# A change to a kernel

A Trainium2 kernel in raw Bass. Each change is traced through the code before it is run; then its result is given, and at the end why.

## The inputs

From the reference program:

~~~python
D_MODEL = 1024
BATCH = 1
SEQ = 512
DEPTH = 2
N_A_LAYERS = DEPTH // 2
N_B_LAYERS = DEPTH - N_A_LAYERS
HEAD_DIM = 64
EPS = 1e-6
ROPE_THETA = 10000.0
MLSTM_HEADS = 4
MLSTM_DV = (3 * D_MODEL // 4) // MLSTM_HEADS
MLSTM_DQK = MLSTM_DV // 2
MLSTM_QK_W = MLSTM_HEADS * MLSTM_DQK
MLSTM_V_W = MLSTM_HEADS * MLSTM_DV
MLSTM_CHUNK = 64
GATE_SOFTCAP = 15.0
M_INIT = -1e30
SWA_Q_HEADS = (3 * D_MODEL // 4) // HEAD_DIM
SWA_KV_HEADS = 4
SWA_Q_W = SWA_Q_HEADS * HEAD_DIM
SWA_KV_W = SWA_KV_HEADS * HEAD_DIM
SWA_WINDOW = 128
MEM_TOKENS = 256
MEM_HEADS = 4
MEM_HEAD_DIM = (D_MODEL // 4) // MEM_HEADS
MEM_W = MEM_HEADS * MEM_HEAD_DIM
A_IN_W = 2 * MLSTM_QK_W + 2 * MLSTM_V_W + 2 * MLSTM_HEADS + MEM_W
B_IN_W = SWA_Q_W + MEM_W
MIX_W = MLSTM_V_W + MEM_W
D_FF = ((8 * D_MODEL // 3 + 255) // 256) * 256
CHUNK = 64
Q_BLOCK = 128
N_MIXERS = 2
HEAD_DIM_2 = 128
N_MEM = 256
MEM_WIDTH = MEM_HEADS * HEAD_DIM_2
MIX_WIDTH = 2 * D_MODEL
CONV_WIDTH = MIX_WIDTH - MEM_WIDTH
def setup_inputs(seed=0):
    out = dict(first_inputs(seed))
    for name, value in second_inputs(seed + 1).items():
        if name != "x":
            out[name + "_2"] = value
    return out
def setup_inputs(seed=0):
    import zlib
    import numpy as np
    out = dict(_drawn_inputs(seed))
    spreads = {}
    factors = {'sinks_b': 6.921,
     'mem_ln_g_2': 7.032,
     'mem_ln_b_2': 8.0,
     'a_conv_b_2': 8.0,
     'a_ln_g_2': 6.067,
     'a_ln_b_2': 8.0,
     'a_post_b_2': 3.908,
     'b_w_mkv_2': 4.938,
     'b_post_b_2': 5.681}
    for name, (base, spread) in spreads.items():
        noise = np.random.default_rng([zlib.crc32(name.encode()), seed]).standard_normal(out[name].shape)
        drawn = base * np.exp(spread * noise) if base else spread * noise
        out[name] = __import__('jax').numpy.asarray(drawn.astype(out[name].dtype))
    for name, factor in factors.items():
        out[name] = (out[name] * factor).astype(out[name].dtype)
    return out
~~~

## The kernel

This version passes the check below. Parts that the changes do not touch are left out, as marked.

~~~python
import math
import numpy as np
import concourse.bass as bass
from concourse import mybir
F32 = mybir.dt.float32
F32R = mybir.dt.float32r
I32 = mybir.dt.int32
ALU = mybir.AluOpType
AF = mybir.ActivationFunctionType
AX = mybir.AxisListType
P = 128
D = 1024
KB = D // P
SEQ = 512
NT = SEQ // P
MEMT = 2
MEM = MEMT * P
# ... lines 18 to 21 left out
LH, LQK, LV = 4, 96, 192
A_IN = 2 * LH * LQK + 2 * LH * LV + 2 * LH + 256
A_CHUNK = A_IN // 6
# ... lines 25 to 29 left out
SH, SKV, HD = 12, 4, 64
DFF = 2816
FB = DFF // P
CONVW, TAPS = 1536, 31
CB = CONVW // P
AH = 12
# ... lines 36 to 39 left out
GC_MEM, GC_LNG, GC_LNB = (0, 8), 16, 24
# ... lines 41 to 53 left out
K_ID, K_ONE = 0, 128
K_BLOCK = 256
K_TRI, K_SWA, K_CAUS, K_INV = K_BLOCK, K_BLOCK + 128, K_BLOCK + 384, K_BLOCK + 896
K_END_1 = K_INV + 32
K_ADM, K_DIST, K_SLOPE = K_BLOCK, K_BLOCK + 512, K_BLOCK + 1024
N_CONST = K_SLOPE + AH
# ... lines 60 to 97 left out
U = {key: at for at, key in enumerate(ORDERED)}
# ... lines 99 to 109 left out
    def mark(self, *event, by=1):
        self.n += by
        if event:
            assert event not in self.table, event
            self.table[event] = self.name, self.n
        return self.sem, by
    def so_far(self):
        return self.name, self.n
# ... lines 118 to 120 left out
    def wait_ge(self, name, value):
        if value > self.covered.get(name, 0):
            self.covered[name] = value
            self.engine.wait_ge(self.tallies[name].sem, value)
# ... lines 125 to 127 left out
def staggered(count, delays):
    return [[(s, step - delays[s]) for s in reversed(range(len(delays))) if 0 <= step - delays[s] < count]
            for step in range(count + delays[-1])]
Y_ORDER = [*range(AH, MIXB), *range(AH)]
def build(nc, x_in, mem_in, mem2_in, pos_in, cols_in, rows_in, const_in, weights_in, out, known):
# ... lines 133 to 137 left out
    def after(*event):
        return known["events"][event] if known else ("loaded", 1)
# ... lines 140 to 146 left out
    T, A, V, G = tally("group_full"), tally("act_done"), tally("dve_done"), tally("pool_done")
    PE, ACT, DVE, POOL, SP = (Waits(e, tallies) for e in (pe, act, dve, pool, sp))
    mem_park = nc.dram_tensor("mem_park", (2, P, 2048), F32, kind="Internal").ap()
    at = [16512]
    def place(name, shape, dtype=F32, offset=None):
        size = 4 * int(np.prod(shape[1:]))
        if offset is None:
            offset, at[0] = at[0], at[0] + (size + 31) // 32 * 32
        return nc.alloc_sbuf_tensor_at(name, shape, dtype, offset=offset)
    const = place("const", [P, N_CONST])
# ... lines 157 to 159 left out
    small = place("small", [P, 256])
# ... lines 161 to 165 left out
    small_rows = place("small_rows", [P, 32])
    x_res = place("x_res", [P, NT, D])
    x_base = at[0]
    XH = place("XH", [P, KB, SEQ], F32R)
    XL = place("XL", [P, KB, SEQ], F32R)
# ... lines 171 to 173 left out
    big = at[0]
    BIG = (229344 - big) // 32 * 32
    assert BIG >= 2 * FB * SEQ * 4 + 4096, BIG
    S_buf = [place(f"S{j}", [P, SEQ], offset=x_base + 2048 * j) for j in range(4)]
    T_buf = [place(f"T{j}", [P, SEQ], offset=x_base + 8192 + 2048 * j) for j in range(4)]
# ... lines 179 to 192 left out
    mix_ffn = [[const[:, K_CAUS:K_CAUS + 512], place("mix_ffn0", [P, 512], offset=big + 94336)[:, :],
# ... lines 194 to 197 left out
    mem_kv1 = [place("mem_kv1_0", [P, 2, 2, 256], offset=big + 41088),
               place("mem_kv1_1", [P, 2, 2, 256], offset=big + 90240)]
    m2_parts = [place(f"m2_{part}", [P, KB, MEM], F32R, offset=o) for part, o in (("high", big + 16384), ("low", big + 77952))]
    scr2 = [place(f"scr2_{j}", [P, MEM], offset=big + 86144 + 1024 * j) for j in range(2)]
    m2_keys = place("m2_keys", [P, 1024], offset=big + 40960)
    m2_values = place("m2_values", [P, 1024], offset=big + 86144)
    mem_tok = [place("mem_tok0", [P, MEMT, D], offset=big + 57344), place("mem_tok1", [P, MEMT, D], offset=big + 77952)]
    pos = place("pos", [P, NT], I32, offset=big + 36864)
# ... lines 206 to 211 stand in the diff
    kT = place("kT", [P, 2, SEQ], offset=big + 24576)
    kT_swapped = place("kT_swapped", [P, 2, SEQ], offset=big + 28672)
    qT = place("qT", [P, KB, SEQ], offset=big + 45184)
    Y = place("Y", [P, MIXB, SEQ], offset=big)
# ... lines 216 to 244 left out
    S_dsa = [place(f"Sd{j}", [P, SEQ], offset=o) for j, o in enumerate(
        (misc + 20480, misc + 22528, misc + 24576, row_at + 6144))]
    T_dsa = [place(f"Td{j}", [P, SEQ], offset=row_at + 2048 * j) for j in range(3)]
    silu = [row_b[:, 0:512], row_b[:, 512:1024]]
    bank = [nc.alloc_psum_tensor(f"bank{b}", [P, SEQ], F32) for b in range(8)]
    ident = const[:, K_ID:K_ID + P]
# ... lines 251 to 256 stand in the diff
    def take_bank(ring, *group):
        first, count = {"product": (0, 4), "spare": (4, 4), "all": (0, 8), "beside": (0, 2), "six": (2, 6), "five": (3, 5), "third": (2, 1), "fourth": (3, 1), "jobs": (6, 2), "sums": (7, 1)}[ring]
        b = first + turn.get(ring, 0) % count
        turn[ring] = turn.get(ring, 0) + 1
        if b in held:
            PE.wait_ge(*after("emptied", *held[b]))
        held[b] = group
        banks_of[group] = b
        return bank[b]
    def bank_of(*group):
        return bank[known["banks"][group] if known else 0]
    split, lowered, lowered_pool = [0], [0], [U[A_SLOTS[2]]]
    def load_units_sp():
        for u in range(2, N_UNITS):
# ... lines 271 to 273 left out
            SP.wait_ge("split_lo", u - 1)
# ... lines 275 to 283 left out
    def split_act():
# ... lines 285 to 291 left out
        for q, (s, gain) in enumerate(blocks):
            act.activation(WH[j][:, s], RAW[j][:, s], AF.Copy, scale=gain).then_inc(
                *(hi.mark() if q == len(blocks) - 1 else A.mark("block", u, q)))
        if not blocks:
            act.activation(WH[j][:, :], RAW[j][:, :], AF.Copy).then_inc(*hi.mark())
    def lower_pool():
# ... lines 298 to 300 left out
        pool.tensor_tensor(WL[j][:, :], RAW[j][:, :], WH[j][:, :].bitcast(F32), ALU.subtract).then_inc(*lo.mark())
    def lower_dve(between=()):
# ... lines 303 to 307 left out
        for q, (s, gain) in enumerate(blocks):
            last = q == len(blocks) - 1
# ... lines 310 to 319 left out
    def split_quarter_act(q):
# ... lines 321 to 325 left out
        last = q == 3
# ... lines 327 to 329 left out
    def lower_quarter_dve(q):
        u, j = lowered[0], lowered[0] % 2
        s = slice(q * UNIT // 4, (q + 1) * UNIT // 4)
        last = q == 3
# ... lines 334 to 341 left out
        pe.matmul(ps, ah, bh, start=first, stop=False)
        pe.matmul(ps, ah, bl, start=False, stop=False)
        return pe.matmul(ps, al, bh, start=False, stop=last)
    FEATURE_STEPS = 18
    def feature_step_pe(k, u, n=SEQ, widths=(P, P), first=0, source=None, half=None,
# ... lines 347 to 351 left out
        if k == 0:
            PE.wait_ge("split_lo", u + 1)
        elif k <= 2 * KB:
# ... lines 355 to 362 left out
            if kb == KB - 1 and half != 0:
                mm.then_inc(*(used if c else T).mark("full", u, c))
# ... lines 365 to 367 left out
    def chunk_tile_pe(u, group, t, k0, n, k_blocks, tokens, per_unit=4, first=0, ring="product", last=False):
        ks, j = range(k0, min(k0 + per_unit, k_blocks)), u % 2
        if k0 == 0:
            take_bank(ring, *group, t)
        ps = bank[banks_of[(*group, t)]]
        for kb in ks:
            th, tl, k = tokens(kb)
            tt = slice(first + t * P, first + (t + 1) * P)
            s = slice((kb - k0) * n, (kb - k0 + 1) * n)
            mm = three_passes(ps[:, 0:n], th[:, k, tt], tl[:, k, tt], WH[j][:, s], WL[j][:, s],
                              kb == 0, kb == k_blocks - 1)
        if ks[-1] == k_blocks - 1:
            mm.then_inc(*(used if last else T).mark("full", *group, t))
        elif last:
            mm.then_inc(*used.mark())
    def chunk_unit_pe(u, group, k0, n, k_blocks, tiles, tokens, per_unit=4, first=0, ready=None, ring="product"):
        PE.wait_ge("split_lo", u + 1)
        if ready is not None:
            PE.wait_ge(*after(*ready, min(k0 + per_unit, k_blocks) - 1))
        for t in range(tiles):
            chunk_tile_pe(u, group, t, k0, n, k_blocks, tokens, per_unit, first, ring, t == tiles - 1)
    TAIL = [(0, 0), (1, 0), (0, 1), (1, 1), (2, 0), (3, 0), (2, 1), (3, 1)]
    def chunk_pe(u, group, n, k_blocks, tiles, tokens, per_unit=4, first=0, ready=None):
        for i, k0 in enumerate(range(0, k_blocks, per_unit)):
# ... lines 392 to 397 stand in the diff
        return Y_high, Y_low, kb
    def from_h(kb):
        return HH, HL, kb
    def chunk_out_act(group, tiles, dst, sums=None, units=1):
        for _ in range(units - 1):
            split_act()
        for t in range(tiles):
            ACT.wait_ge(*after("full", *group, t))
            ps = bank_of(*group, t)[:, 0:dst(t).shape[-1]] if known else bank[0]
            if sums is None:
                act.activation(dst(t), ps, AF.Copy).then_inc(*A.mark("emptied", *group, t))
            else:
                act.activation(dst(t), ps, AF.Copy).then_inc(*A.mark())
                ACT.wait_ge(*A.so_far())
                act.activation(ps, ps, AF.Square, scale=1.0 / 32, accum_out=sums(t)).then_inc(
# ... lines 413 to 417 left out
    def first_loads_sp():
# ... lines 419 to 423 left out
        sp.dma_start(const[:, 0:K_BLOCK], const_in[:, 0:K_BLOCK]).then_inc(*loaded_first.mark(by=16))
# ... lines 425 to 429 left out
        sp.dma_start(const[:, K_BLOCK:K_END_1], const_in[:, K_BLOCK:K_END_1]).then_inc(*loaded.mark(by=16))
        sp.dma_start(cols[:, 0:GC_MIXPRE[0]], cols_in[:, 0:GC_MIXPRE[0]]).then_inc(*loaded.mark(by=16))
        sp.dma_start(pos[:, :], pos_in).then_inc(*loaded.mark("constants", by=16))
    def first_loads_pool():
# ... lines 434 to 437 left out
        pool.dma_start(small_rows[:, 0:2 * LH + SH],
                       rows_in[R_GATE:N_ROWS].rearrange("(a n) -> a n", a=1).partition_broadcast(P)
                       ).then_inc(*pooled.mark("small_rows", by=16))
# ... lines 441 to 444 left out
    def root_pool(v, eps, name):
        pool.tensor_tensor(v, v, eps[:, 0:v.shape[-1]] if known else eps, ALU.add).then_inc(*G.mark())
# ... lines 447 to 456 left out
    def turn_tile_pe(name, src, t, ring="spare", halves=range(2)):
# ... lines 458 to 463 left out
    def parts_of_tile_act(name, t, high=None, halves=range(2)):
        high = XH if high is None else high
# ... lines 466 to 470 left out
    def parts_of_tile_dve(name, t, parts=None, halves=range(2)):
        high, low = parts or (XH, XL)
# ... lines 473 to 483 left out
    def mix_squares_act(group, c, t, mix):
        ACT.wait_ge(*after("full", *group, t))
        act.activation(mix(t), bank_of(*group, t)[:, :], AF.Square, scale=1.0 / 32,
                       accum_out=mix_squares[:, c + 2 * t:c + 2 * t + 1]).then_inc(*A.mark("mix_squared", *group, t))
# ... lines 488 to 507 left out
    def tail_pe(name, group, u, k0, k_blocks, tokens, pre):
        for t, b in TAIL:
            if t == 0:
                PE.wait_ge("split_lo", u + b + 1)
            if (t, b) == (3, 1):
                turn_normed_pe(name, 0, pre)
            chunk_tile_pe(u + b, group, t, k0 + 4 * b, 512, k_blocks, tokens, last=t == NT - 1)
        turn_normed_pe(name, 1, pre)
# ... lines 516 to 633 left out
        for kb in range(KB):
# ... lines 635 to 639 left out
        for kb in range(KB):
# ... lines 641 to 661 left out
        for layer in range(2):
# ... lines 663 to 669 left out
        for layer in range(2):
# ... lines 671 to 725 left out
        for kind, shift in ((1, 0.0), (0, 0.25)):
# ... lines 727 to 745 left out
        for kind in (1, 0):
# ... lines 747 to 909 left out
        ps = take_bank("spare", "log_sums")
# ... lines 911 to 922 left out
        act.activation(gates, gates, AF.Tanh, scale=1.0 / SOFTCAP).then_inc(*A.mark())
# ... lines 924 to 926 left out
        act.activation(nlf, e_f, AF.Ln, bias=1.0).then_inc(*A.mark("log_forget"))
# ... lines 928 to 949 left out
    FIRST_JOBS = [(kind, 4 * t + h) for t in range(NT) for kind, h in
                  (("lstm", 0), ("lstm", 1), ("lstm", 2), ("mem", 0), ("mem", 1), ("lstm", 3), ("mem", 2), ("mem", 3))]
    FIRST_PE = staggered(len(FIRST_JOBS), (0, 1, 3, 5))
# ... lines 953 to 956 left out
    def S_of(i, w, layer=0):
        return (S_buf if layer else S_lstm)[i % 4][:, 0:w]
    def T_of(i, w, layer=0):
        ring = T_buf if layer else T_lstm
        return ring[i % len(ring)][:, 0:w]
    def turned(i):
        kind, k = FIRST_JOBS[i]
        return (("turn", "lstm", k), ("lstm_out", k)) if kind == "lstm" else (("turn", "mem", 0, k), ("mem_out", 0, k))
    def last_columns_pe(t, b, q):
        u, kb = U["in_a", 2 * LAST + b], 4 * b + q
# ... lines 967 to 970 left out
        s, tt = slice(q * A_CHUNK, (q + 1) * A_CHUNK), slice(t * P, (t + 1) * P)
        mm = three_passes(bank[banks_of["in_a", LAST, t]][:, 0:A_CHUNK], XH[:, kb, tt], XL[:, kb, tt], WH[u % 2][:, s],
                          WL[u % 2][:, s], kb == 0, kb == KB - 1)
# ... lines 974 to 977 left out
    FIRST_FILL = {first + q: (what, t, b, q) for first, what, t, b in (
# ... lines 979 to 983 left out
        u, kb = U["out", 0, b], 4 * b + q
# ... lines 985 to 989 left out
        s, tt = slice(q * 512, (q + 1) * 512), slice(t * P, (t + 1) * P)
# ... lines 991 to 1045 left out
        turn_tile_pe(("mixed", 0), mixed, t, ring, [half])
    def turn_scores_pe(name, S, w, ring="all"):
        ps = take_bank(ring, "turn", *name)
        for c in range(w // P):
            mm = pe.transpose(ps[:, c * P:(c + 1) * P], S[:, c * P:(c + 1) * P], ident)
        mm.then_inc(*T.mark("full", "turn", *name))
    def turn_scores_act(name, dst, w):
        ACT.wait_ge(*after("full", "turn", *name))
        act.activation(dst, bank_of("turn", *name)[:, 0:w], AF.Copy).then_inc(*A.mark("emptied", "turn", *name))
    def mlstm_act():
        in_a_tile_act(LAST, 0)
        for n in range(max(max(TURN_STEPS), len(FIRST_ACT)) + 1):
            for stage, i in FIRST_ACT[n] if n < len(FIRST_ACT) else []:
                kind, j = FIRST_JOBS[i]
# ... lines 1060 to 1071 left out
                else:
                    ACT.wait_ge(*after("full", "lstm_out", j))
                    ACT.wait_ge(*after("lstm_recip", j))
                    act.activation(mixed[:, t, h * LV:(h + 1) * LV], bank_of("lstm_out", j)[:, 0:LV], AF.Copy,
                                   scale=stat(4, i)).then_inc(*A.mark("emptied", "lstm_out", j))
# ... lines 1077 to 1084 left out
                parts_of_tile_act(("mixed", 0), t, halves=[half])
    def mlstm_dve():
        DVE.wait_ge(*after("emptied", "qk", 2 * LH - 1))
        for n in range(max(max(TURN_STEPS) + 1, len(FIRST_DVE)) + 1):
            for stage, i in FIRST_DVE[n] if n < len(FIRST_DVE) else []:
                kind, j = FIRST_JOBS[i]
# ... lines 1091 to 1123 left out
                parts_of_tile_dve(("mixed", 0), t, halves=[half])
    MEM_JOBS = [(t, h) for t in range(NT) for h in range(4)]
    def memory_job_pe(stage, i, k, layer, qb, ring):
        t, h = MEM_JOBS[k]
        if stage == 0:
            r = slice(64 * (h % 2), 64 * (h % 2) + 64)
            ps = take_bank(ring, "mem", layer, k)
            pe.matmul(ps[:, 0:MEM], qb(h // 2)[r, t * P:(t + 1) * P], mem_kv1[layer][r, 0, h // 2, :], start=True,
                      stop=True).then_inc(*T.mark("full", "mem", layer, k))
        elif stage == 2:
            PE.wait_ge(*after("mem_recip", layer, k))
            turn_scores_pe(("mem", layer, k), S_of(i, MEM, layer), MEM, ring)
        elif stage == 3:
            PE.wait_ge(*after("emptied", "turn", "mem", layer, k))
            ps = take_bank(ring, "mem_out", layer, k)
            for c in range(MEMT):
                mm = pe.matmul(ps[:, 0:64], T_of(i, SEQ, layer)[:, c * P:(c + 1) * P],
                               mem_kv1[layer][:, 1, c, h * 64:(h + 1) * 64], start=c == 0, stop=c == MEMT - 1)
            mm.then_inc(*T.mark("full", "mem_out", layer, k))
    def memory_job_act(stage, i, k, layer, turned_before=()):
        if stage == 0:
            ACT.wait_ge(*after("mem_max", layer, k))
            if turned_before:
                ACT.wait_ge(*after("full", *turned_before))
            act.activation(S_of(i, MEM, layer), bank_of("mem", layer, k)[:, 0:MEM], AF.Exp, bias=stat(1, i), scale=HD ** -0.5,
                           accum_out=stat(2, i)).then_inc(*A.mark("emptied", "mem", layer, k))
        elif stage == 2:
            turn_scores_act(("mem", layer, k), T_of(i, MEM, layer), MEM)
    def memory_job_dve(stage, i, k, layer):
        t, h = MEM_JOBS[k]
        if stage == 0:
            DVE.wait_ge(*after("full", "mem", layer, k))
            dve.tensor_reduce(stat(0, i), bank_of("mem", layer, k)[:, 0:MEM], AX.X, ALU.max).then_inc(*V.mark())
            DVE.wait_ge(*V.so_far())
            dve.tensor_scalar(stat(1, i), stat(0, i), -HD ** -0.5, None, ALU.mult).then_inc(*V.mark("mem_max", layer, k))
        elif stage == 1:
            DVE.wait_ge(*after("emptied", "mem", layer, k))
            dve.reciprocal(stat(4, i), stat(2, i)).then_inc(*V.mark("mem_recip", layer, k))
        elif stage == 3:
            DVE.wait_ge(*after("full", "mem_out", layer, k))
            dve.tensor_scalar(mixed[:, t, 768 + h * 64:832 + h * 64], bank_of("mem_out", layer, k)[:, 0:64], stat(4, i),
                              None, ALU.mult).then_inc(*V.mark("emptied", "mem_out", layer, k))
    head_squares = small[:, 64:80]
    def head_square_act(j):
# ... lines 1168 to 1171 left out
        act.activation(squares_junk[j % 2][:, :], mixed[:, t, h * LV:(h + 1) * LV], AF.Square, scale=LV ** -0.5,
                       accum_out=head_squares[:, j:j + 1]).then_inc(*A.mark("head_squared", j))
    def head_norm_pool():
        for j in range(LH * NT):
            mean_square = head_squares[:, j:j + 1]
            POOL.wait_ge(*after("head_squared", j))
            pool.tensor_scalar(mean_square, mean_square, EPS, None, ALU.add).then_inc(*G.mark())
            POOL.wait_ge(*G.so_far())
            pool.tensor_tensor(mean_square, mean_square, minus_half[:, 0:1], ALU.pow).then_inc(*G.mark("head_root", j))
    def head_norm_dve(j):
        t, h = divmod(j, LH)
        s = slice(h * LV, (h + 1) * LV)
        DVE.wait_ge(*after("head_root", j))
        DVE.wait_ge(*after("head_factor", t))
        dve.scalar_tensor_tensor(out=mixed[:, t, s], in0=mixed[:, t, s], scalar=head_squares[:, j:j + 1],
                                 in1=proj[:, t, COL_O + h * LV:COL_O + (h + 1) * LV], op0=ALU.mult,
                                 op1=ALU.mult).then_inc(*V.mark("head_normed", j))
    def mlstm_pool():
        POOL.wait_ge(*after("m1_squares"))
        load_row_pool("b", R_MLSTM, "mlstm", LH * LV)
# ... lines 1192 to 1240 stand in the diff
            mix_scaled_dve(("out", layer, 0), 0, t, out_mix)
        lower_dve()
        tail_dve(("n1", layer), ("out", layer, 1), (out_mix, last_mix), True)
    def out_first_pool(layer):
        tail_pool(("n1", layer), True)
    def feed_forward_pe(layer):
# ... lines 1247 to 1249 left out
        chunk_pe(U["ffn_out", layer, 0], ("ffn_out", layer, 0), 512, FB, NT, from_h)
        for i in range(4):
            chunk_unit_pe(U["ffn_out", layer, 6 + i], ("ffn_out", layer, 1), 4 * i, 512, FB, NT, from_h)
        tail_pe(("n2", layer), ("ffn_out", layer, 1), U["ffn_out", layer, 10], 16, FB, from_h, False)
    def feed_forward_act(layer):
        if layer:
            ACT.wait_ge(*after("park", 1, "keys"))
        for i in range(FB):
# ... lines 1258 to 1263 left out
            act.activation(HH[:, i, :], silu[i % 2], AF.Copy).then_inc(*A.mark("hidden_high", layer, i))
# ... lines 1265 to 1272 left out
    def feed_forward_dve(layer):
        if layer:
            DVE.wait_ge(*after("park", 1, "values"))
        for i in range(FB):
# ... lines 1277 to 1279 left out
            dve.tensor_tensor(silu[i % 2], silu[i % 2], bank_of(u, 1)[:, :], ALU.mult).then_inc(*V.mark("emptied", u, 1))
            DVE.wait_ge(*after("hidden_high", layer, i))
            dve.tensor_tensor(HL[:, i, :], silu[i % 2], HH[:, i, :].bitcast(F32), ALU.subtract).then_inc(
# ... lines 1283 to 1325 left out
    def turn_all_pe(name, src, blocks, ring="spare"):
# ... lines 1327 to 1335 left out
    def in_b_act():
        for first in range(0, NT, 2):
            for t in range(first, first + 2):
                ACT.wait_ge(*after("full", "kv", t))
                ACT.wait_ge(*after("root", "x", *N2, t))
                act.activation(kv_tok[:, t, :], bank_of("kv", t)[:, :], AF.Copy, scale=x_root[:, t:t + 1]).then_inc(
                    *A.mark("emptied", "kv", t))
            split_act()
        for c in range(2):
# ... lines 1345 to 1350 left out
            for t in range(NT):
                ACT.wait_ge(*after("full", "q", c, t))
                act.activation(q_tok[:, t, 512 * c:512 * c + 512], bank_of("q", c, t)[:, :], AF.Copy,
                               scale=x_root[:, t:t + 1]).then_inc(*A.mark("emptied", "q", c, t))
# ... lines 1355 to 1372 left out
    def rotate_dve(buf, heads, group, first, name, tiles=range(NT), scratch=0):
        n = heads * 32
        for t in tiles:
            DVE.wait_ge(*after("emptied", *group, t))
            v4 = buf[:, t, first * HD:(first + heads) * HD].rearrange("p (h two f) -> p h two f", two=2, f=32)
            x1, x2 = v4[:, :, 0, :], v4[:, :, 1, :]
            cos = rotary[:, 0, t, :].rearrange("p (a f) -> p a f", a=1).to_broadcast([P, heads, 32])
            sin = rotary[:, 1, t, :].rearrange("p (a f) -> p a f", a=1).to_broadcast([P, heads, 32])
            s1 = qT[:, scratch, 0:n].rearrange("p (h f) -> p h f", f=32)
            s2 = qT[:, scratch + 1, 0:n].rearrange("p (h f) -> p h f", f=32)
            dve.tensor_tensor(s1, x1, sin, ALU.mult).then_inc(*V.mark())
            dve.tensor_tensor(s2, x2, sin, ALU.mult).then_inc(*V.mark())
            DVE.wait_ge(*V.so_far())
            dve.tensor_tensor(x1, x1, cos, ALU.mult).then_inc(*V.mark())
            dve.tensor_tensor(x2, x2, cos, ALU.mult).then_inc(*V.mark())
            DVE.wait_ge(*V.so_far())
            dve.tensor_tensor(x1, x1, s2, ALU.subtract).then_inc(*V.mark())
# ... lines 1390 to 1400 stand in the diff
    BESIDE = [(layer, unit, k) for layer in range(2) for unit in range(4)
              for k in range(FEATURE_STEPS if unit < 2 else VALUE_STEPS)]
    QUARTERS = {1 + 2 * q: q for q in range(4)}
    for e, (layer, unit, k) in enumerate(BESIDE):
# ... lines 1405 to 1414 stand in the diff
            return
        layer, unit, k = BESIDE[e]
        u = U["mem2_kv", layer, unit]
        if unit < 2:
            feature_step_pe(k, u, n=MEM, source=m2_parts, ring="beside")
        elif k % 2 == 0:
            t, q, (high, low) = k // KB, k % KB // 2, m2_parts
            kb, s = 4 * (unit - 2) + q, slice(512 * q, 512 * q + 512)
            if k == 0:
                PE.wait_ge("split_lo", u + 1)
            if kb == 0:
                take_bank("beside", "mem2_v", layer, t)
            mm = three_passes(bank[banks_of["mem2_v", layer, t]][:, :], high[:, kb, t * P:(t + 1) * P],
                              low[:, kb, t * P:(t + 1) * P], WH[u % 2][:, s], WL[u % 2][:, s], kb == 0, kb == KB - 1)
            if kb == KB - 1:
                mm.then_inc(*(used if t == MEMT - 1 else T).mark("full", "mem2_v", layer, t))
            elif (t, q) == (MEMT - 1, 3):
                mm.then_inc(*used.mark())
    def beside_act(e):
# ... lines 1434 to 1437 left out
        layer, unit, k = BESIDE[e]
        u = U["mem2_kv", layer, unit]
        if unit < 2 and k in (KB, FEATURE_STEPS - 1):
# ... lines 1441 to 1444 left out
            act.activation(m2_keys[:, MEM * (2 * unit + c):MEM * (2 * unit + c + 1)], bank_of(u, c)[:, 0:MEM],
                           AF.Copy).then_inc(*A.mark("emptied", u, c))
        elif unit == 3 and k % KB == KB - 1:
# ... lines 1448 to 1451 left out
            act.activation(m2_values[:, 512 * t:512 * t + 512], bank_of("mem2_v", layer, t)[:, :], AF.Copy).then_inc(
# ... lines 1453 to 1457 left out
        for layer in range(2):
# ... lines 1459 to 1462 left out
    def sliding_pe():
        for t in range(NT):
            PE.wait_ge(*after("emptied", "q", 1, t))
        turn_all_pe("qT", q_tok, EARLY_BLOCKS[4:])
# ... lines 1467 to 1500 stand in the diff
            return
        t, h = SWA[i - 16]
        g, w = h // 3, band(t)
        r = slice(64 * (h % 2), 64 * (h % 2) + 64)
        keys = kT if h % 2 == g % 2 else kT_swapped
        if (t, h) == (0, 2 * LATE_BLOCKS[0]):
            PE.wait_ge(*after("emptied", "qT", LATE_BLOCKS[-1]))
# ... lines 1508 to 1562 stand in the diff
        memory2_pool()
        park_pool()
    JOB_DELAYS = (1, 3, 4, 5)
    def job_steps(count):
        steps = []
        for step in range(count + 6):
            now = [(s, step - 1 - d) for s, d in ((3, 5), (2, 4), (1, 3), (0, 1)) if 0 <= step - 1 - d < count]
            query = 0 <= step < count
            steps += [now] + ([] if len(now) == 4 and query else [[]])
        return steps
    ATT_SCALE = P ** -0.5
    def second_memory_job(layer, t, h, S_ring, T_ring, i):
        kv = kv2[layer]
        return dict(query=Y[:, AH + h, t * P:(t + 1) * P], keys=kv[:, h * MEM:(h + 1) * MEM], width=MEM,
                    value=lambda c: kv[:, 1024 + 512 * c + h * P:1024 + 512 * c + (h + 1) * P], S=S_ring[i % len(S_ring)],
                    T=T_ring[i % len(T_ring)], out=Y[:, AH + h, t * P:(t + 1) * P], bias=None, rings=(len(S_ring), len(T_ring)))
    def job_pe(stage, name, i, job, ring="spare"):
        w = job["width"]
        if stage == 0:
            ps = take_bank(ring, name, i)
            pe.matmul(ps[:, 0:w], job["query"], job["keys"], start=True, stop=True).then_inc(*T.mark("full", name, i))
        elif stage == 2:
# ... lines 1585 to 1588 left out
            mm.then_inc(*T.mark("full", "turn", name, i))
        elif stage == 3:
            PE.wait_ge(*after("emptied", "turn", name, i))
# ... lines 1592 to 1595 left out
            mm.then_inc(*T.mark("full", "out", name, i))
    def job_act(stage, name, i, job):
        w = job["width"]
        S = job["S"][:, 0:w]
        if stage == 0:
            ACT.wait_ge(*after("job_max", name, i))
            if job["bias"] is None:
                if i >= job["rings"][0]:
                    ACT.wait_ge(*after("full", "turn", name, i - job["rings"][0]))
                act.activation(S, bank_of(name, i)[:, 0:w], AF.Exp, bias=stat(1, i), scale=ATT_SCALE,
                               accum_out=stat(2, i)).then_inc(*A.mark("emptied", name, i))
            else:
                act.activation(S, S, AF.Exp, bias=stat(1, i), accum_out=stat(2, i)).then_inc(*A.mark("exp", name, i))
        elif stage == 1 and name == "mem_a":
            ACT.wait_ge(*after("reciprocal", name, i))
# ... lines 1611 to 1620 left out
    def job_dve(stage, name, i, job):
        w = job["width"]
        S = job["S"][:, 0:w]
# ... lines 1624 to 1632 left out
            dve.tensor_scalar(stat(1, i), stat(0, i), -ATT_SCALE if job["bias"] is None else -1.0, None, ALU.mult).then_inc(
                *V.mark("job_max", name, i))
# ... lines 1635 to 1645 left out
            dve.scalar_tensor_tensor(out=job["S"][:, 0:job["width"]], in0=dist, scalar=slope, in1=chosen, op0=ALU.mult,
                                     op1=ALU.add).then_inc(*V.mark("bias", name, i))
# ... lines 1648 to 1670 left out
    def back_tail_pe(name, tokens, ring, between=()):
# ... lines 1672 to 1833 left out
        for step, now in enumerate(staggered(CB, (0, 2, 3))):
# ... lines 1835 to 1856 left out
        dve.tensor_tensor(conv_in[c][:, PAD:PAD + SEQ], glu_buffer(c), bank_of(u, 0)[:, :], ALU.mult).then_inc(*V.mark("emptied", u, 0))
    def tap_dve(c, k):
        so_far, source = bank[4 + c % 2][:, :], conv_in[c][:, k:k + SEQ]
# ... lines 1860 to 1866 left out
        out, event = (Y[:, c, :], ("convolved", c)) if k == TAPS - 1 else (so_far, ("tap", c, k))
# ... lines 1868 to 1913 left out
        for step, now in enumerate(staggered(CB, (0, 2, 3))):
# ... lines 1915 to 1988 left out
        ps = take_bank("spare", "wi")
# ... lines 1990 to 1993 left out
        ps = take_bank("spare", "values")
# ... lines 1995 to 2070 left out
        steps = FEATURE_STEPS * len(select_units(t))
# ... lines 2072 to 2079 left out
        for event in (("emptied", "values"), ("emptied", "wi"), ("ki_twice",)):
# ... lines 2081 to 2117 left out
    def sparse_jobs():
        jobs = []
        for i in range(4):
            for g in range(3):
                h = 3 * i + g
                for t in range(NT):
                    w, n = (t + 1) * P, 16 * i + 5 * g + t
                    jobs.append(dict(head=h, query=Y[:, h, t * P:(t + 1) * P], keys=dkT[:, 0:w], width=w, value=lambda c: d_val[:, c, :],
                                     S=S_dsa[n % 4], T=T_dsa[n % 3], out=Y[:, h, t * P:(t + 1) * P], rings=(4, 3),
                                     bias=(const[:, K_DIST + 512 - w:K_DIST + 512], const[:, K_SLOPE + h:K_SLOPE + h + 1],
# ... lines 2128 to 2131 left out
    B_JOBS = job_steps(64)
# ... lines 2133 to 2135 left out
    def gate_steps(lag):
        at = {}
        for h in range(AH):
            last = 16 * (h // 3) + 5 * (h % 3) + NT - 1
            step = next(n for n, now in enumerate(B_JOBS) if (3, last) in now) + lag
# ... lines 2141 to 2146 left out
        for event in (("sel", NT - 1), ("kv2", 1), ("emptied", U["b_mem_q", 1], 1)):
# ... lines 2148 to 2218 left out
        for step in staggered(len(GATED_LATE), (0, 1)):
# ... lines 2220 to 2247 left out
    def program_pe():
        in_a_pe()
        mlstm_pe()
        out_first_pe(0)
# ... lines 2252 to 2258 stand in the diff
        select_pe()
        gate_b_pe()
        last_pe()
    def program_act():
# ... lines 2263 to 2337 left out
    for layer in range(2):
        feature_blocks([("mem_kv", layer, 0)], a["w_mem_kv"][layer], run(0, 2))
        token_chunks([("mem_kv", layer, 1)], a["w_mem_kv"][layer][:, 256:], 256, per_unit=8)
    for layer, w in enumerate((a["a_w_mkv_2"][0], a["b_w_mkv_2"][0])):
# ... lines 2342 to 2347 left out
    for layer in range(2):
# ... lines 2349 to 2399 left out
~~~

## The check

Each version is built for the chip and then run in the instruction-level simulator with its race detector on. The run must end, and the outputs must be finite and agree with the reference within bounds. A version can fail by a data race, a semaphore race, a deadlock, NaN or inf, wrong values, a read of memory that it has not written, or a refusal by the build. The simulator fills memory that was never written with NaN and refuses most reads of bytes that still belong to an earlier tile.

## Change 1, to the kernel above

~~~diff
--- before.py
+++ after.py
@@ -206,6 +206,7 @@
     qkT = place("qkT", [P, 2 * LH, SEQ], offset=big + 45184)
     mixed = place("mixed", [P, NT, D], offset=big + 61568)
     m1_parts = [place(f"m1_{part}", [P, KB, MEM], F32R, offset=big + o) for part, o in (("high", 65536), ("low", 73728))]
+    mixed_high = place("mixed_high", [P, KB, SEQ], F32R, offset=big + 61568)
     mqT = place("mqT", [P, 2, SEQ], offset=big + 77952)
     q_tok = place("q_tok", [P, NT, D], offset=big)
     kv_tok = place("kv_tok", [P, NT, 2 * SKV * HD], offset=big + 32768)
@@ -251,6 +252,8 @@
     ones = const[:, K_ONE:K_ONE + P]
     def col(base, k):
         return cols[:, base + k:base + k + 1]
+    def stat_pair(kind, p):
+        return small[:, 16 + 8 * kind + 2 * (p % 4):18 + 8 * kind + 2 * (p % 4)]
     def stat(kind, i):
         return small[:, 16 + 8 * kind + i % 8:17 + 8 * kind + i % 8]
     turn, held = {}, {}
@@ -392,6 +395,8 @@
             chunk_unit_pe(u + i, group, k0, n, k_blocks, tiles, tokens, per_unit, first, ready)
     def from_x(kb):
         return XH, XL, kb
+    def from_mixed(kb):
+        return mixed_high, XL, kb
     def from_y(kb):
         return Y_high, Y_low, Y_ORDER[kb]
     def from_blocks(kb):
@@ -1192,49 +1197,33 @@
         POOL.wait_ge(*after("m1_squared"))
         load_row_pool("a", R_MIXPOST[0], "mix_post0")
         head_norm_pool()
-    def turn_mixed_pe(layer, ready):
-        for event in ready:
-            PE.wait_ge(*after(*event))
-        for kb in range(KB):
-            ps = take_bank("spare", "mixed", layer, kb)
+    LATE_TILE = [(0, 1), (1, 1), (3, 0), (2, 1), (3, 1)]
+    def out_tile_pe(t, b):
+        if t == 0:
+            PE.wait_ge("split_lo", U["out", 1, b] + 1)
+        PE.wait_ge(*after("emptied", "slide_out", last_pair(t)))
+        chunk_tile_pe(U["out", 1, b], ("out", 1, 0), t, 4 * b, 512, KB, from_mixed,
+                      ring=("beside", "beside", "third", "fourth")[t], last=t == NT - 1)
+    def out_first_pe(layer):
+        if layer:
+            out_tile_pe(3, 0)
             for t in range(NT):
-                mm = pe.transpose(ps[:, t * P:(t + 1) * P], mixed[:, t, kb * P:(kb + 1) * P], ident)
-            mm.then_inc(*T.mark("full", "mixed", layer, kb))
-    def turn_mixed_act(layer):
-        for kb in range(KB):
-            ACT.wait_ge(*after("full", "mixed", layer, kb))
-            act.activation(XH[:, kb, :], bank_of("mixed", layer, kb)[:, :], AF.Copy).then_inc(*A.mark("high", "mixed", layer, kb))
-    def turn_mixed_dve(layer):
-        for kb in range(KB):
-            DVE.wait_ge(*after("high", "mixed", layer, kb))
-            dve.scalar_tensor_tensor(out=XL[:, kb, :], in0=bank_of("mixed", layer, kb)[:, :], scalar=1.0,
-                                     in1=XH[:, kb, :].bitcast(F32), op0=ALU.mult, op1=ALU.subtract).then_inc(
-                *V.mark("emptied", "mixed", layer, kb))
-    LATE_TILE = [(0, 1), (1, 1), (3, 0), (2, 1), (3, 1)]
-    def out_first_pe(layer, ready=()):
-        if layer:
-            turn_mixed_pe(layer, ready)
-            PE.wait_ge(*after("emptied", "mixed", layer, KB - 1))
-            chunk_pe(U["out", layer, 0], ("out", layer, 0), 512, KB, NT, from_x)
+                out_tile_pe(t, 1)
         else:
             PE.wait_ge("split_lo", U["out", 0, 1] + 1)
             for t, b in LATE_TILE:
                 PE.wait_ge(*after("emptied", "mixed", 0, t, 1))
                 chunk_tile_pe(U["out", 0, b], ("out", 0, 0), t, 4 * b, 512, KB, from_x, ring="fourth",
                               last=t == NT - 1)
-        tail_pe(("n1", layer), ("out", layer, 1), U["out", layer, 2], 0, KB, from_x, True)
+        tail_pe(("n1", layer), ("out", layer, 1), U["out", layer, 2], 0, KB, from_mixed if layer else from_x, True)
         head_pe(("n1", layer), U["ffn_in", layer, 0], True)
     def out_first_act(layer):
-        if layer:
-            turn_mixed_act(layer)
         split_act()
         for t in range(NT):
             mix_squares_act(("out", layer, 0), 0, t, out_mix)
         split_act()
         tail_act(("n1", layer), ("out", layer, 1), True)
     def out_first_dve(layer):
-        if layer:
-            turn_mixed_dve(layer)
         lower_dve()
         DVE.wait_ge(*after("row", f"mix_post{layer}"))
         for t in range(NT):
@@ -1390,11 +1379,10 @@
             dve.tensor_tensor(x2, x2, s1, ALU.add).then_inc(*(V.mark("rotated", name) if t == NT - 1 else V.mark()))
             DVE.wait_ge(*V.so_far())
     SWA = [(t, h) for t in range(NT) for h in range(SH)]
-    SLIDE_ORDER = staggered(16 + len(SWA), (0, 2, 3, 5))
-    EARLY_BLOCKS, LATE_BLOCKS, LATE_STEP = (0, 1, 2, 3, 6, 7), (4, 5), 15
-    SLIDE_PE = [[(stage, i) for stage, i in step if stage or i % 2 == 0] for step in SLIDE_ORDER]
-    def slide_name(i):
-        return ("mem", 1, i) if i < 16 else ("swa", i - 16)
+    PAIRS = 8 + len(SWA) // 2
+    TURN_LAG, VALUE_LAG, PART_LAG = 2, 3, 4
+    SLIDE_STEPS = PAIRS + PART_LAG
+    EARLY_BLOCKS, LATE_BLOCKS, LATE_STEP = (0, 1, 2, 3, 6, 7), (4, 5), 8
     def band(t):
         return P if t == 0 else 2 * P
     VALUE_STEPS = 2 * KB
@@ -1405,10 +1393,10 @@
         if k == (FEATURE_STEPS if unit < 2 else VALUE_STEPS) - 1:
             for q in range(4):
                 QUARTERS[e + 1 + 2 * q] = q
-    BESIDE_LAGS = 2, 3
+    BESIDE_LAGS = 1, 2
     BESIDE_ENTRIES = max(QUARTERS) + 1
     def beside(n, lag=0):
-        steps, n = len(SLIDE_ORDER) - BESIDE_LAGS[1], n - lag
+        steps, n = PAIRS + 1, n - lag
         return range(BESIDE_ENTRIES * n // steps, BESIDE_ENTRIES * (n + 1) // steps) if 0 <= n < steps else []
     def beside_pe(e):
         if e >= len(BESIDE):
@@ -1467,34 +1455,58 @@
         PE.wait_ge(*after("emptied", "qT", EARLY_BLOCKS[-1]))
         PE.wait_ge(*after("swapped", 1, 1))
         PE.wait_ge(*after("low", "m2", KB - 1))
-        for n, step in enumerate(SLIDE_PE):
+        for n in range(SLIDE_STEPS):
             if n == LATE_STEP:
                 PE.wait_ge(*after("rotated", ("q", 1)))
                 turn_all_pe("qT", q_tok, LATE_BLOCKS, "six")
+            step = [(stage, n - lag) for stage, lag in ((2, VALUE_LAG), (1, TURN_LAG), (0, 0)) if 0 <= n - lag < PAIRS]
             other = beside(n)
             for stream, k in woven(len(step), len(other)):
                 if stream == 1:
                     beside_pe(other[k])
                     continue
-                stage, i = step[k]
+                stage, p = step[k]
                 if stage == 0:
-                    slide_scores_pe(i)
-                    slide_scores_pe(i + 1)
-                elif i < 16:
-                    memory_job_pe(stage, i, i, 1, None, "six")
-                elif stage == 2:
-                    PE.wait_ge(*after("swa_recip", i - 16))
-                    turn_scores_pe(("swa", i - 16), S_of(i, SEQ, 1), band(SWA[i - 16][0]), "six")
-                elif stage == 3:
-                    t, h = SWA[i - 16]
-                    PE.wait_ge(*after("emptied", "turn", "swa", i - 16))
-                    ps = take_bank("six", "swa_out", i - 16)
-                    n_keys = band(t) // P
-                    for c in range(n_keys):
-                        mm = pe.matmul(ps[:, 0:HD], T_of(i, SEQ, 1)[:, c * P:(c + 1) * P],
-                                       kv_tok[:, t - n_keys + 1 + c, 256 + h // 3 * HD:256 + (h // 3 + 1) * HD],
-                                       start=c == 0, stop=c == n_keys - 1)
-                    mm.then_inc(*T.mark("full", "swa_out", i - 16))
+                    slide_scores_pe(2 * p)
+                    slide_scores_pe(2 * p + 1)
+                elif stage == 1:
+                    slide_turn_pe(p)
+                else:
+                    slide_values_pe(p)
+            if n >= PAIRS and n < PAIRS + 3:
+                out_tile_pe(n - PAIRS, 0)
+    def slide_width(p):
+        return MEM if p < 8 else band(SWA[2 * p - 16][0])
+    def slide_scores_of(i):
+        w = slide_width(i // 2)
+        return S_buf[i // 2 % 4][:, w * (i % 2):w * (i % 2) + w]
+    def slide_value(i, c):
+        if i < 16:
+            h = MEM_JOBS[i][1]
+            return mem_kv1[1][:, 1, c, h * HD:(h + 1) * HD]
+        t, h = SWA[i - 16]
+        return kv_tok[:, t - band(t) // P + 1 + c, 256 + h // 3 * HD:256 + (h // 3 + 1) * HD]
+    def pair_place(p):
+        t, h = MEM_JOBS[2 * p] if p < 8 else SWA[2 * p - 16]
+        return (6 if p < 8 else 0) + h // 2, slice(t * P, (t + 1) * P)
+    def last_pair(t):
+        return 8 + SH // 2 * (t + 1) - 1
+    def slide_turn_pe(p):
+        PE.wait_ge(*after("slide_scaled", p))
+        ps = take_bank("six", "slide_turn", p)
+        for c in range(2 * slide_width(p) // P):
+            mm = pe.transpose(ps[:, c * P:(c + 1) * P], S_buf[p % 4][:, c * P:(c + 1) * P], ident)
+        mm.then_inc(*T.mark("full", "slide_turn", p))
+    def slide_values_pe(p):
+        PE.wait_ge(*after("emptied", "slide_turn", p))
+        ps = take_bank("six", "slide_out", p)
+        n = slide_width(p) // P
+        for c in range(n):
+            for i in range(2):
+                mm = pe.matmul(ps[HD * i:HD * i + HD, 0:P], slide_value(2 * p + i, c),
+                               T_buf[p % 4][:, (n * i + c) * P:(n * i + c + 1) * P], start=c == 0, stop=c == n - 1)
+                if c == n - 1:
+                    mm.then_inc(*(T.mark("full", "slide_out", p) if i else T.mark()))
     def slide_scores_pe(i):
         if i < 16:
             memory_job_pe(0, i, i, 1, lambda c: qT[:, 6 + c, :], "six")
@@ -1508,55 +1520,91 @@
         ps = take_bank("six", "swa", i - 16)
         pe.matmul(ps[:, 0:w], qT[r, h // 2, t * P:(t + 1) * P], keys[r, g // 2, (t + 1) * P - w:(t + 1) * P],
                   start=True, stop=True).then_inc(*T.mark("full", "swa", i - 16))
+    def slide_turn_act(p):
+        w = 2 * slide_width(p)
+        ACT.wait_ge(*after("full", "slide_turn", p))
+        act.activation(T_buf[p % 4][:, 0:w], bank_of("slide_turn", p)[:, 0:w], AF.Copy).then_inc(
+            *A.mark("emptied", "slide_turn", p))
+    def slide_high_act(p):
+        kb, tt = pair_place(p)
+        ACT.wait_ge(*after("full", "slide_out", p))
+        act.activation(mixed_high[:, kb, tt], bank_of("slide_out", p)[:, 0:P], AF.Copy).then_inc(
+            *A.mark("high", "slide_out", p))
+    def slide_exp_act(p):
+        ACT.wait_ge(*after("slide_max", p))
+        if p < 8 and p >= 4:
+            ACT.wait_ge(*after("full", "slide_turn", p - 4))
+        for i in range(2 * p, 2 * p + 2):
+            S = slide_scores_of(i)
+            if p < 8:
+                act.activation(S, bank_of("mem", 1, i)[:, 0:MEM], AF.Exp, bias=stat(1, i), scale=HD ** -0.5,
+                               accum_out=stat(2, i)).then_inc(*A.mark("emptied", "mem", 1, i))
+            else:
+                act.activation(S, S, AF.Exp, bias=stat(1, i), accum_out=stat(2, i)).then_inc(*A.mark())
+        if p >= 8:
+            act.activation(stat_pair(3, p), stat_pair(3, p), AF.Exp).then_inc(*A.mark("slide_exp", p))
     def sliding_act():
         turn_all_act("qT", EARLY_BLOCKS[4:], qT)
-        for n, step in enumerate(SLIDE_ORDER):
+        for n in range(SLIDE_STEPS + BESIDE_LAGS[1]):
             if n == LATE_STEP:
                 turn_all_act("qT", LATE_BLOCKS, qT)
-            for stage, i in step:
-                if i < 16:
-                    memory_job_act(stage, i, i, 1, ("turn", *slide_name(i - 4)) if i >= 4 else ())
-                    continue
-                t, h = SWA[i - 16]
-                w = band(t)
-                if stage == 0:
-                    ACT.wait_ge(*after("swa_max", i - 16))
-                    act.activation(S_of(i, w, 1), S_of(i, w, 1), AF.Exp, bias=stat(1, i), accum_out=stat(2, i)).then_inc(*A.mark())
-                    act.activation(stat(3, i), small_rows[:, 8 + h:9 + h], AF.Exp, bias=stat(1, i)).then_inc(
-                        *A.mark("swa_exp", i - 16))
-                elif stage == 2:
-                    turn_scores_act(("swa", i - 16), T_of(i, w, 1), w)
+            if 0 <= n - PART_LAG < PAIRS:
+                slide_high_act(n - PART_LAG)
+            if 0 <= n - TURN_LAG < PAIRS:
+                slide_turn_act(n - TURN_LAG)
+            if n < PAIRS:
+                slide_exp_act(n)
             for other in beside(n, BESIDE_LAGS[0]):
                 beside_act(other)
+    def slide_max_dve(p):
+        for i in range(2 * p, 2 * p + 2):
+            if p < 8:
+                DVE.wait_ge(*after("full", "mem", 1, i))
+                dve.tensor_reduce(stat(0, i), bank_of("mem", 1, i)[:, 0:MEM], AX.X, ALU.max).then_inc(*V.mark())
+                continue
+            t, h = SWA[i - 16]
+            w = band(t)
+            DVE.wait_ge(*after("full", "swa", i - 16))
+            DVE.wait_ge(*after("full", "slide_turn", p - 4))
+            dve.tensor_tensor_reduce(slide_scores_of(i), bank_of("swa", i - 16)[:, 0:w], const[:, K_SWA + 256 - w:K_SWA + 256],
+                                     HD ** -0.5, small_rows[:, 8 + h:9 + h], ALU.add, ALU.max,
+                                     stat(0, i)).then_inc(*V.mark("emptied", "swa", i - 16))
+        DVE.wait_ge(*V.so_far())
+        dve.tensor_scalar(stat_pair(1, p), stat_pair(0, p), -HD ** -0.5 if p < 8 else -1.0, None, ALU.mult).then_inc(
+            *(V.mark("slide_max", p) if p < 8 else V.mark()))
+        if p >= 8:
+            h = SWA[2 * p - 16][1]
+            dve.tensor_tensor(stat_pair(3, p), small_rows[:, 8 + h:10 + h], stat_pair(0, p), ALU.subtract).then_inc(
+                *V.mark("slide_max", p))
+    def slide_scaled_dve(p):
+        if p < 8:
+            DVE.wait_ge(*after("emptied", "mem", 1, 2 * p + 1))
+        else:
+            DVE.wait_ge(*after("slide_exp", p))
+            dve.tensor_tensor(stat_pair(2, p), stat_pair(2, p), stat_pair(3, p), ALU.add).then_inc(*V.mark())
+            DVE.wait_ge(*V.so_far())
+        dve.reciprocal(stat_pair(4, p), stat_pair(2, p)).then_inc(*V.mark())
+        DVE.wait_ge(*V.so_far())
+        for i in range(2 * p, 2 * p + 2):
+            S = slide_scores_of(i)
+            dve.tensor_scalar(S, S, stat(4, i), None, ALU.mult).then_inc(*(V.mark("slide_scaled", p) if i % 2 else V.mark()))
+    def slide_low_dve(p):
+        kb, tt = pair_place(p)
+        DVE.wait_ge(*after("high", "slide_out", p))
+        dve.tensor_tensor(XL[:, kb, tt], bank_of("slide_out", p)[:, 0:P], mixed_high[:, kb, tt].bitcast(F32),
+                          ALU.subtract).then_inc(*V.mark("emptied", "slide_out", p))
     def sliding_dve():
-        for n, step in enumerate(SLIDE_ORDER):
-            for stage, i in step:
-                if i < 16:
-                    memory_job_dve(stage, i, i, 1)
-                    continue
-                t, h = SWA[i - 16]
-                w = band(t)
-                if stage == 0:
-                    DVE.wait_ge(*after("full", "swa", i - 16))
-                    DVE.wait_ge(*after("full", "turn", *slide_name(i - 4)))
-                    dve.tensor_tensor_reduce(S_of(i, w, 1), bank_of("swa", i - 16)[:, 0:w], const[:, K_SWA + 256 - w:K_SWA + 256],
-                                             HD ** -0.5, small_rows[:, 8 + h:9 + h], ALU.add, ALU.max,
-                                             stat(0, i)).then_inc(*V.mark("emptied", "swa", i - 16))
-                    DVE.wait_ge(*V.so_far())
-                    dve.tensor_scalar(stat(1, i), stat(0, i), -1.0, None, ALU.mult).then_inc(*V.mark("swa_max", i - 16))
-                elif stage == 1:
-                    DVE.wait_ge(*after("swa_exp", i - 16))
-                    dve.tensor_tensor(stat(2, i), stat(2, i), stat(3, i), ALU.add).then_inc(*V.mark())
-                    DVE.wait_ge(*V.so_far())
-                    dve.reciprocal(stat(4, i), stat(2, i)).then_inc(*V.mark("swa_recip", i - 16))
-                elif stage == 3:
-                    DVE.wait_ge(*after("full", "swa_out", i - 16))
-                    dve.tensor_scalar(mixed[:, t, h * HD:(h + 1) * HD], bank_of("swa_out", i - 16)[:, 0:HD], stat(4, i), None,
-                                      ALU.mult).then_inc(*V.mark("emptied", "swa_out", i - 16))
+        for n in range(SLIDE_STEPS + BESIDE_LAGS[1]):
+            if 0 <= n - 1 < PAIRS:
+                slide_scaled_dve(n - 1)
+            if n < PAIRS:
+                slide_max_dve(n)
+            if 0 <= n - PART_LAG < PAIRS:
+                slide_low_dve(n - PART_LAG)
             for other in beside(n, BESIDE_LAGS[1]):
                 beside_dve(other)
-            if n % 3 == 2 and n < 12:
-                rotate_dve(q_tok, SH - KB, ("q", 1), KB, ("q", 1), range(n // 3, n // 3 + 1), LATE_BLOCKS[0])
+            if 1 <= n <= NT:
+                rotate_dve(q_tok, SH - KB, ("q", 1), KB, ("q", 1), range(n - 1, n), LATE_BLOCKS[0])
     def sliding_pool():
         POOL.wait_ge(*after("emptied", "ffn_out", 0, 1, NT - 1))
         load_row_pool("a", R_MIXPOST[1], "mix_post1")
@@ -2252,7 +2300,7 @@
         feed_forward_pe(0)
         in_b_pe()
         sliding_pe()
-        out_first_pe(1, [("emptied", "swa_out", 47)])
+        out_first_pe(1)
         feed_forward_pe(1)
         conv_pe()
         index_pe()
~~~

### Trace

1. The hunks, in order.
- `mixed_high`, F32R [128, 8, 512], on the 16384 bytes of `mixed` at `big + 61568`.
- `stat_pair`: two adjacent `stat` columns of `small`, slot `p % 4`.
- `from_mixed`: tokens from `mixed_high` and `XL`.
- `turn_mixed_*` removed; `out_tile_pe` added on rings beside, beside, third, fourth; `out_first_pe(1)` and its tail read `from_mixed`.
- `PAIRS` = 8 + 24 = 32, lags 2, 3, 4, `SLIDE_STEPS` = 36, `LATE_STEP` = 8.
- `BESIDE_LAGS` = 1, 2; beside entries spread over 33 steps.
- `sliding_pe`: per step values, turn, two scores, all on ring "six"; out tiles at n = 32, 33, 34.
- New ACT and DVE pair functions with events `slide_max`, `slide_exp`, `slide_scaled`, `slide_turn`, `slide_out`; the rotation moves to n = 1..4.
- `out_first_pe(1)` loses its `swa_out` wait.

2. Operand legality. `slide_values_pe` writes `ps[0:64, 0:128]` and `ps[64:128, 0:128]`, with a [128, 64] stationary and a [128, 128] moving operand. Output starts 0 and 64 are column tile positions. The two groups alternate, each with its own `start=c == 0`. Does the second start clear the first group's bits? The Trainium skill, "PSUM — Partial Sum Buffer", states that the cleared region is the bank times the quadrants written, and that groups in different quadrants are independent. Group 0 uses quadrants 0-1 and group 1 quadrants 2-3, so both sums hold. `slide_turn_pe` writes at most 2·256 = 512 fp32 columns, one bank. `slide_low_dve` has one PSUM input.

3. First writer of the new name. `slide_high_act(p)` writes `mixed_high[:, kb, tt]`. Pairs 0..7 give kb = 6, 7 for t = 0..3; pairs 8..31 give kb = 0..5 per tile. All 8 × 4 blocks are covered, and `slide_low_dve` covers the same blocks of `XL`. `out_tile_pe(t, b)` waits on `"emptied", "slide_out", last_pair(t)` = 13, 19, 25, 31, a DVE count reached after the matching `"high"` marks. The placement of `out_mix` and `last_mix` is left out.

4. Ring "six" by hand. It is `(2, 6)`: bank = 2 + turn % 6, and `take_bank` runs `PE.wait_ge(*after("emptied", *held[b]))` on the previous holder. The list `((2, VALUE_LAG), (1, TURN_LAG), (0, 0))` puts values first, then turn, then scores. With the turn counted from 0 (another start only relabels the banks):
- n = 0: mem 0 → bank 2, mem 1 → bank 3.
- n = 1: mem 2 → 4, mem 3 → 5.
- n = 2: turn 0 → 6, mem 4 → 7, mem 5 → 2 (holder mem 0).
- n = 3: out 0 → 3 (mem 1), turn 1 → 4 (mem 2), mem 6 → 5 (mem 3), mem 7 → 6 (turn 0).
- n = 4: out 1 → 7 (mem 4), turn 2 → 2 (mem 5), mem 8 → 3 (holder `slide_out` 0), mem 9 → 4 (turn 1).
`beside_pe` takes only ring "beside", banks 0 and 1, and leaves this count alone. The body of `woven` is left out; it is indexed as `step[k]`.

5. Steps 0 to 3: can each holder be emptied? `"emptied", "mem", 1, i` is marked in `slide_exp_act(i // 2)`, which waits on `slide_max` of that pair, which waits on `"full", "mem", 1, i`. Mem 0 and 1 are emptied at ACT step 0, mem 2 and 3 at ACT step 1. Turn 0 needs `slide_scaled` 0, marked at DVE step 1, and is emptied by `slide_turn_act(0)` at ACT step 2, ahead of `slide_exp_act(2)`. Each of these depends only on PE work issued before the waiting take, so PE reaches n = 4.

6. Step 4 on PE and DVE. Out 1 and turn 2 need mem 4 and mem 5 emptied (ACT step 2), `"emptied", "slide_turn", 1` (ACT step 3) and `slide_scaled` 2 (DVE step 3); all are met. Then `slide_scores_pe(8)` calls `memory_job_pe(0, 8, 8, 1, ..., "six")`, whose `take_bank` lands on bank 3 and waits on `"emptied", "slide_out", 0`. That event is marked only in `slide_low_dve(0)`: `V.mark("emptied", "slide_out", p)`. In `sliding_dve`, step n = 4 runs in this order: `slide_scaled_dve(3)`, `slide_max_dve(4)`, then `slide_low_dve(4 - PART_LAG)` = `slide_low_dve(0)`. `slide_max_dve(4)` opens with `DVE.wait_ge(*after("full", "mem", 1, i))` for i = 8. That mark belongs to the matmul that PE issues after the bank wait. Does anything let `slide_low_dve(0)` pass ahead? The wait stands earlier in DVE's own instruction stream, and the Trainium skill, "PSUM — Partial Sum Buffer", gives the VectorE queue as strict FIFO. Can `covered` drop either wait? It drops only values already waited for; PE's highest DVE value so far is `slide_scaled` 2, from DVE step 3, below the mark of step 4, and DVE has not waited on any T value at or past `"full", "mem", 1, 8`. PE waits on DVE and DVE waits on PE: the cycle is closed.

7. The cycle is structural. In the steady state there are four takes per step, so score 2n reuses the bank taken six turns earlier, `slide_out` n − 4, and `slide_low_dve(n - 4)` follows `slide_max_dve(n)`. For n = 20 score 40 would wait on `slide_out` 16 in the same way. No timing changes this.

8. Races before the stall. `S_buf` lies on `XH`; ACT's first write follows `slide_max` 0, hence `"full", "mem", 1, 0`, issued after `PE.wait_ge(*after("emptied", "q", 1, t))`. `slide_scaled_dve(p)` waits on `"emptied", "mem", 1, 2 * p + 1`, a count that includes the exp of 2p, and puts `DVE.wait_ge(*V.so_far())` between reciprocal and scale. Slots of `stat_pair`, `S_buf` and `T_buf` are first reused at p = 4, which never starts. The rotation at n = 1..3 works on `q_tok` columns 512:768 with scratch `qT[:, 4]` and `qT[:, 5]`, while the memory scores read `qT[:, 6 + c]`: disjoint bytes.

9. The end of the loop, briefly. `BESIDE` has 2·(36 + 32) = 136 entries and `BESIDE_ENTRIES` = 143. The quarters at 120..126 fall by beside step 29 (143·29 // 33 = 125, 143·30 // 33 = 130), that is DVE step 31, ahead of the `split_lo` wait at n = 32; which unit they split is left out. The last "six" take is out 31 at n = 34, before `out_tile_pe(2, 0)` claims bank 2, so no second cycle shows there.

10. Removed waits. With `turn_mixed_pe` go the waits on `swa_out` 47 and on `"emptied", "mixed", 1, 7`; the `last_pair(t)` wait takes over both roles. Whether omitted lines name a removed event is left out.

11. Weighing. The printed lines show no illegal operand and no unordered access ahead of step 4 of the sliding phase. The PE–DVE cycle over bank reuse, `"emptied", "slide_out", 0` against `"full", "mem", 1, 8`, is certain on every schedule and is met first; anything about `out_mix` or later values lies behind it. The run should stall there as a deadlock.

Verdict before the run: it deadlocks (chance of passing: 2 in 100).

### Result

The version deadlocked.

~~~text
DeadlockException: Deadlock detected!
simulate(): machine quiescent with 62 timeline(s) still parked — deadlock:
  core 0 I-11772: parked on SemWait { wait: SyncWait { sync_type: semaphore, id: 121, ant_name: Some("dve_done"), wait_mode: sem_ge_imm, wait_value: Some(725), wait_reg: None }, receive_overhead_ns: 8 }
  core 0 I-15075: parked on SemWait { wait: SyncWait { sync_type: semaphore, id: 119, ant_name: Some("group_full"), wait_mode: sem_ge_imm, wait_value: Some(241), wait_reg: None }, receive_overhead_ns: 7 }
[cut]
~~~

## Trying a fix

Step 6 found it: `dve_done` 725 is likely the count of `"emptied", "slide_out", 0`, and `group_full` 241 likely `"full", "mem", 1, 8`; the other parked timelines are cut. The repair must let `slide_low_dve(n - PART_LAG)` precede `slide_max_dve(n)`, keeping ring, lags and both waits.

~~~diff
--- before.py
+++ after.py
@@ -1598,8 +1598,8 @@
             if 0 <= n - 1 < PAIRS:
                 slide_scaled_dve(n - 1)
+            if 0 <= n - PART_LAG < PAIRS:
+                slide_low_dve(n - PART_LAG)
             if n < PAIRS:
                 slide_max_dve(n)
-            if 0 <= n - PART_LAG < PAIRS:
-                slide_low_dve(n - PART_LAG)
             for other in beside(n, BESIDE_LAGS[1]):
                 beside_dve(other)
~~~

`slide_low_dve(n - 4)` then needs only values issued at PE step n - 1 and the high part that opens ACT step n, so score 2n gets its bank; the two late turns at n = 8 keep this order. Hidden risks remain: beside entries 68 and 120 need a `split_lo` from DVE steps 15 and 27, behind `slide_max_dve`, so `woven` must place them after the scores, and `out_mix` may overlap `mixed_high`. A pass is more likely than not. Chance of passing: 71 in 100.

The patched version passed the check.

The pass confirms that this order clears the stall. The patched version was not run on a chip. The patch cures the fault and gives up nothing of the change; by the printed lines the head of the DVE step should serve too. The forecast's "needs only" is false: `slide_low_dve(n - 4)` also stands behind `slide_scaled_dve(n - 1)`, and at n = 8 `turn_all_act` opens the ACT step. Its remarks on `woven` and the `split_lo` units guess at left-out lines.

## Why change 1 failed

The rule comes from the code and from the strict FIFO of the VectorE queue: a wait blocks what follows in its engine's stream, so the instruction that empties a bank must not stand behind a wait on that bank's next filling. Before the change, `staggered` listed each step's stages in reverse, so DVE ran stage 3, which emptied an output bank, before stage 0 waited for new scores. A chip would hang too (not run), since the waits are unsatisfiable on any timing.

The trace in hindsight. The forecast was right, by the real cause. Step 4's bank count holds on recount, and step 6 closed the cycle. Step 9's count holds too: the last entry of layer 1, unit 2 is 68 + 18 + 18 + 16 − 1 = 119, so its quarters sit at 120, 122, 124, 126 (119 + 1 + 2q), and 126 lies in beside step 29 (entries 125 to 129). Step 7's "No timing changes this" holds. Steps 4 (`woven`), 3 (`out_mix`), 9 (units split) and 10 rested on left-out lines. The patched version differs from the failing one only in the DVE order, so in the simulator those doubts hid no fault; on a chip, not run.

To carry over. When a software pipeline changes its lags or its takes per step on a PSUM bank ring, number the takes to find each bank's previous holder. Then check that the instruction emptying that holder stands, in its engine's stream, before any wait on the new filling or on later work of the engine that fills the bank, and that no wait ahead of it leads to that filling through another engine.
